# A change to a kernel

A Trainium2 kernel in raw Bass. Each change is traced through the code before it is run; then its result is given, and at the end why.

## The inputs

From the reference program:

~~~python
D_MODEL = 1024
BATCH = 1
SEQ = 512
DEPTH = 4
N_MIXERS = 3
EPS = 1e-6
CHUNK = 128
A_WIDTH = 2 * D_MODEL
A_GROUPS = 8
A_GROUP_DIM = A_WIDTH // A_GROUPS
HEAD_DIM = 128
B_HEADS = D_MODEL // HEAD_DIM
B_PATTERNS = ((128, 1), (512, 4), (2048, 16))
N_B_GROUPS = len(B_PATTERNS)
B_WIDTH = B_HEADS * HEAD_DIM
B_IN_WIDTH = 3 * N_B_GROUPS * B_WIDTH + B_WIDTH
ROPE_DIM = HEAD_DIM // 4
ROPE_THETA = 500000.0
POOL_SIZES = (2, 4, 8, 16)
N_POOL = len(POOL_SIZES)
C_WIDTH = 2 * D_MODEL
C_GROUP = C_WIDTH // N_POOL
N_A = (DEPTH + 2) // 3
N_B = (DEPTH + 1) // 3
N_C = DEPTH // 3
DEPTH_2 = 2
GRID_W = 64
CTX_LEN = 256
N_LAYERS_A = (DEPTH_2 + 2) // N_MIXERS
N_LAYERS_B = (DEPTH_2 + 1) // N_MIXERS
N_LAYERS_C = DEPTH_2 // N_MIXERS
N_MOD = 6
HEAD_DIM_2 = 64
N_HEADS = D_MODEL // (2 * HEAD_DIM_2)
V_HEAD_DIM = 2 * HEAD_DIM_2
Q_BLOCK = 128
ROPE_THETA_2 = 10000.0
D_FF = 4 * D_MODEL
HYENA_EMB_DIM = 33
HYENA_FILTER_ORDER = 64
HYENA_SHORT_WIDTH = 3
CONV_WIDTH = 31
def setup_inputs(seed=0):
    out = dict(first_inputs(seed))
    for name, value in second_inputs(seed + 1).items():
        if name != "x":
            out[name + "_2"] = value
    return out
def setup_inputs(seed=0):
    import zlib
    import numpy as np
    out = dict(_drawn_inputs(seed))
    spreads = {}
    factors = {'b_q_gain': 7.577,
     'b_k_gain': 6.677,
     'norm_mix_pre_2': 3.272,
     'norm_mix_post_2': 4.014,
     'norm_mlp_pre_2': 3.641,
     'norm_mlp_post_2': 4.183,
     'attn_lambda_2': 8.0,
     'attn_subln_2': 7.015,
     'hy_b_in_2': 5.621,
     'hy_b_short_2': 6.767,
     'hy_filt_freq_2': 5.085,
     'hy_b_out_2': 8.0}
    for name, (base, spread) in spreads.items():
        noise = np.random.default_rng([zlib.crc32(name.encode()), seed]).standard_normal(out[name].shape)
        drawn = base * np.exp(spread * noise) if base else spread * noise
        out[name] = jnp.asarray(drawn.astype(out[name].dtype))
    for name, factor in factors.items():
        out[name] = (out[name] * factor).astype(out[name].dtype)
    return out
~~~

## The kernel

This version passes the check below. Parts that the changes do not touch are left out, as marked.

~~~python
from contextlib import ExitStack
import numpy as np
import concourse.bass as bass
from concourse import mybir
F32 = mybir.dt.float32
F32R = mybir.dt.float32r
BF16 = mybir.dt.bfloat16
ALU = mybir.AluOpType
ACT = mybir.ActivationFunctionType
AX = mybir.AxisListType
P = 128
S = 512
D = 1024
KD = D // P
TT = S // P
# ... lines 16 to 20 left out
NEG = -1e30
# ... lines 22 to 29 left out
SWAP = [(i + 16) % 32 for i in range(32)]
# ... lines 31 to 50 left out
class Signal:
# ... lines 52 to 54 left out
    def did(self, *event):
        self.n += self.step
        self.at[event] = self.n
        return self.sem, self.step
    def also(self, *event):
        self.at[event] = self.n
    def of(self, *event):
        return self.sem, (self.counted[event] if self.counted is not None else 1)
    def now(self):
        return self.sem, max(self.n, 1)
class Silent:
    def then_inc(self, *a):
        return self
    def wait_ge(self, *a):
        return self
    def sem_inc(self, *a):
        return self
    def matmul(self, *a, **k):
        return self
    transpose = activation = tensor_tensor = tensor_scalar = scalar_tensor_tensor = tensor_copy = matmul
    reciprocal = memset = stream_shuffle = tensor_tensor_reduce = tensor_reduce = affine_select = dma_start = matmul
class Env:
    pass
B_UNITS = 8
def by_class(ap):
# ... lines 80 to 85 stand in the diff
    return ap.rearrange("a (r q n) -> a q r n", r=4, q=4)[:, q]
D_HEADS = 8
D_UNITS = D_HEADS * TT
FILTER_AT = {25 + 4 * half + t: (half, t) for half in range(2) for t in range(TT)}
H_PARTS = [(0, 0), (0, 1), (0, 2), (1, 0), (1, 1), (1, 2), (2, 1), (2, 2), (3, 1), (3, 2), (2, 0), (3, 0)]
# ... lines 91 to 101 left out
        for half in range(2):
# ... lines 103 to 146 left out
def setting(nc, ctx, I):
    E = Env()
    def sb(name, shape, dt=F32, st=ctx):
        return st.enter_context(nc.sbuf_tensor(name, shape, dt))
    def phase(*tensors):
        with ExitStack() as st:
            return [sb(n, s, d, st) for n, s, d in tensors]
    E.x = sb("x", [P, KD, S])
    E.Yh, E.Yl = phase(("Yh", [P, KD, S], F32R), ("Yl", [P, KD, S], F32R))
    _, E.hdX = phase(("overYl7", [P, 2 * KD - 1, S], F32), ("hdX", [64, S], F32))
    E.fY, = phase(("fY", [P, 2 * KD, S], F32))
    E.wtH, _, E.pwH = phase(("wtH", [P, TT, 512], F32), ("overY1", [P, TT, S], F32), ("pwH", [P, 4, S], F32))
    sb("overY", [P, 2 * KD, S])
# ... lines 160 to 166 stand in the diff
    E.sc2 = sb("sc2", [P, KD, 2])
# ... lines 168 to 174 stand in the diff
    E.psx = ctx.enter_context(nc.psum_tensor("psx", [P, 4, S], F32))
    E.psf = E.psx[:].rearrange("p b n -> p (b n)")
    E.tmpf = E.tmp[:].rearrange("p b n -> p (b n)")
    E.kspec = nc.dram_tensor("kspec", (2, TT, P, D), F32).ap()
    sb("line", [P, 16])
    with ExitStack() as over:
        E.Ah, E.Al = sb("Ah", [P, KD, S], F32R, over), sb("Al", [P, KD, S], F32R, over)
        E.stage, E.rows = phase(("stage", [P, TT, D], F32), ("rows", [P, 4, P], F32))
        E.vA, E.wsT, E.bA, E.szA, E.modw, E.macc, E.ssA, E.vst = phase(
            ("vA", [P, TT, AW], F32), ("wsT", [P, 8, P], F32), ("bA", [P, 8, P], F32), ("szA", [P, 2, S], F32),
            ("modw", [P, 2, 2, 512], F32), ("macc", [P, 512], F32), ("ssA", [P, 16], F32), ("vst", [P, 2, S], F32))
# ... lines 186 to 192 stand in the diff
        (E.QD1, E.KD1, E.VD1, E.QD0, E.KD0, E.VD0, E.Uh, E.Ul, E.PD, E.ropeD, E.stD, E.colF) = phase(
            ("QD1", [P, 2, S], F32), ("KD1", [P, 2, NK], F32), ("VD1", [P, TT + CT, 256], F32),
            ("QD0", [P, 2, S], F32), ("KD0", [P, 2, NK], F32), ("VD0", [P, TT + CT, 256], F32),
            ("Uh", [P, KD, CTX], F32R), ("Ul", [P, KD, CTX], F32R), ("PD", [P, 2, NK], F32),
            ("ropeD", [P, 2, S], F32), ("stD", [P, 24], F32), ("colF", [P, 16], F32))
        E.cst, E.xctx, E.csq, E.zF, E.kF, E.aF, E.hdF, E.w1F, E.w2F = phase(
            ("cst", [P, CT, D], F32), ("xctx", [P, KD, CTX], F32), ("csq", [P, 4, CTX], F32), ("zF", [33, S], F32),
            ("kF", [64, S], F32), ("aF", [64, S], F32), ("hdF", [64, 2, S], F32), ("w1F", [33, 64], F32), ("w2F", [64, 2, 64], F32))
        _, E.hsF, E.tabF = phase(("overD1", [P, 8, S], F32), ("hsF", [P, 2, 2, TT, 512], F32), ("tabF", [P, 2, TT, 256], F32))
        E.yt, = phase(("yt", [P, KD, S], F32))
        E.x0H, E.wH, _, E.uH = phase(("x0H", [P, KD, S], F32), ("wH", [P, KD, S], F32), ("over1", [P, 2, TT, 512], F32),
                                     ("uH", [P, 2, S + 2], F32))
    E.dlF, E.woF, E.decF, E.kcF = phase(("dlF", [P, D], F32), ("woF", [64, 2 * D], F32), ("decF", [P, 2, S], F32), ("kcF", [P, 2, 2, 512], F32))
    E.leave, = phase(("leave", [P, TT, D], F32))
    E.kS11, _, E.tabI, _, E.tabH, E.kS10, _, E.soH = phase(
        ("kS11", [P, 2, 2, 512], F32), ("overAh", [P, TT, S], F32), ("tabI", [P, 2, 2, 512], F32), ("over0", [P, TT + 2 * KD, S], F32),
        ("tabH", [P, 2, TT, 256], F32), ("kS10", [P, 2, 2, 512], F32), ("overu", [P, TT, 512], F32), ("soH", [P, 512], F32))
    _, E.sumH = phase(("over00", [P, 4 * KD + TT, S], F32), ("sumH", [P, 4, S], F32))
    E.kS0 = E.fY[:].rearrange("p (w h f) n -> p w h f n", w=2, h=2)[:, :, 1, :, :]
    E.p1D = E.rs[:].rearrange("p a n -> p (a n)")[:, 0:NK]
    E.wsr = E.vst[:].rearrange("p a n -> p (a n)").rearrange("p (g n) -> p g n", g=8)
    E.PT, E.gateB = (E.tmp, E.PTB), (E.sq[:, 0, :], E.szB[:])
    E.QD, E.KD, E.VD = (E.QD0, E.QD1), (E.KD0, E.KD1), (E.VD0, E.VD1)
    E.lamD = E.PD[:, 0, 0:256].rearrange("p (a n) -> p a n", a=4)
    E.panels, E.at = panels_of(I)
    E.I = I
# ... lines 219 to 231 left out
def pk(E, name, i):
    return E.PK[:, COL[name] + i:COL[name] + i + 1]
def shift(E, l, c, k, ctx=False):
# ... lines 235 to 237 left out
    E.signals = {n: Signal(s, step, counted and counted[n]) for n, (s, step) in sems.items()}
    E.T, E.X, E.HI, E.LO, E.A, E.V, E.G = (E.signals[n] for n in ("tile", "aux", "hi", "lo", "act", "dve", "pool"))
    E.RAW = [E.signals[f"raw{s}"] for s in range(SLOTS)]
    E.MODW = [E.signals["modw0"], E.signals["modw1"]]
    E.STK = [E.signals[f"stk{n}"] for n in range(4)]
# ... lines 243 to 260 left out
def pool_program(E, pool):
    A, V, G, HI, LO, X = E.A, E.V, E.G, E.HI, E.LO, E.X
    x, tmp = E.x, E.tmp
# ... lines 264 to 274 left out
    def norm(L, hi, lo, cols=S):
        for k in range(1, KD, 2):
            pool.wait_ge(*A.of("nh", L, k))
            pool.tensor_tensor(lo[:, k, :], tmp[:, k % 4, 0:cols], hi[:, k, :].bitcast(F32), ALU.subtract).then_inc(*G.did("h", L, k))
# ... lines 279 to 288 left out
        for half in range(2):
# ... lines 290 to 311 left out
    def rope(i, t):
        g, qk, f = t // 4, t // 2 % 2, t % 2
        q = (E.KB if qk else E.QB)[0:32, g, f, :]
        spare = E.acc[0:32, :] if t % 2 else tmp[0:32, 3, :]
        pool.wait_ge(*V.of("B", "swap", i, t))
        pool.tensor_tensor(q, q, E.ropeB[:, 0, :], ALU.mult).then_inc(*G.did("B", "cos", i, t))
        pool.wait_ge(*G.of("B", "cos", i, t))
        pool.wait_ge(*V.of("B", "rp", i, t))
        pool.tensor_tensor(q, q, spare, ALU.add).then_inc(*G.did("B", "rope", i, t))
# ... lines 321 to 330 left out
    def post(L, half=None):
        pool.wait_ge(*A.of("post_in", L))
        for k in range(1, KD, 2):
            pool.wait_ge(*(V.of("px", L, k - 3) if k >= 3 else V.of("pt", L, k)))
            pool.tensor_tensor(x[:, k, :], x[:, k, :], tmp[:, k % 4, :], ALU.add).then_inc(*G.did("px", L, k))
# ... lines 336 to 338 left out
    def folded(half, n):
# ... lines 340 to 345 left out
        pool.tensor_tensor(even, odd if w else even, even if w else odd, ALU.subtract).then_inc(*G.did("F", "kc", half, fi, w))
    def attention():
# ... lines 348 to 352 left out
        for half in range(2):
            for t in range(TT):
# ... lines 355 to 357 left out
                pool.tensor_tensor(E.hsF[:, half, 1, t, :], m1, m2, ALU.subtract).then_inc(*G.did("F", "hs", half, t))
        out("D", 0)
        post("D", 0)
    def mlp(L, half=None):
# ... lines 362 to 370 left out
    def hyena():
        norm("H", E.Ah, E.Al)
        def mirror(half, fi):
# ... lines 374 to 392 left out
            pool.tensor_tensor(mr, mr, t, ALU.subtract).then_inc(*G.did())
# ... lines 394 to 419 left out
    G.also("end", "D")
    mlp("M0", 1)
    G.also("end", "M0")
    hyena()
# ... lines 424 to 430 stand in the diff
    def into(b):
        if b in emptied:
            pe.wait_ge(*emptied[b])
    def begin(*name):
# ... lines 435 to 442 left out
    def part(W, p, k, c0, c1, kt):
        return W[:, p % SLOTS, :].rearrange("p (k n) -> p k n", k=kt)[:, k, c0:c1]
    def tile_f(p, n, hi, lo, b, event, emptied_by, ready=None, kt=KD, cols=S):
# ... lines 446 to 452 left out
        emptied[b] = emptied_by
# ... lines 454 to 460 left out
        emptied[b] = emptied_by
# ... lines 462 to 507 left out
    def norm_sums(L, before):
        into(6)
        awake(10)
        pe.wait_ge(*V.of("acc", before))
        rms_sum(E.acc[:], psx[:, 2, :], ("rsum", L), classes=(L == "B"))
        emptied[6] = A.of("rsq", L)
# ... lines 514 to 517 left out
        emptied[7] = V.of("nt", L, 7)
        awake(7)
    def square_sum(k, event, cols=S):
        pe.matmul(psx[:, 2, 0:cols], ones[:], sq[:, k % 2, 0:cols], start=(k == 0), stop=(k == KD - 1)).then_inc(*X.did(*event))
    def out(L, half, done=0):
# ... lines 523 to 530 left out
    def preamble():
        pe.wait_ge(*E.signals["ld_x"].of(TT - 1))
        pe.wait_ge(*E.signals["ld_ident"].of())
        pe.wait_ge(*V.of("ones"))
# ... lines 535 to 546 left out
        emptied[6] = A.of("rsq", "A0")
# ... lines 548 to 554 left out
        emptied[4] = V.of("PK")
        awake(24)
    def mixer_a(L, j, before):
# ... lines 558 to 588 left out
        for half in range(2):
            for q in range(4 * half, 4 * half + 4):
# ... lines 591 to 596 left out
                for f in range(2):
# ... lines 598 to 602 left out
                    emptied[4 + 2 * f] = V.of(L, "mixr", q, f)
# ... lines 604 to 608 left out
            if half:
                T.also("h_end", L)
                emptied[5] = V.of("mod", L)
            out(L, half)
    def mixer_b():
        QB, KB, VB, PB = E.QB, E.KB, E.VB, E.PB
        norm_sums("B", "A0")
# ... lines 616 to 624 stand in the diff
                p = E.at["B", "qk", i, g, w]
            else:
                p = begin("B", "qk", i, g, w)
            if i + t == 0:
                first_f("B", p, (0, 1), [("B", "qk", 0, n) for n in range(2)], [A.of("B", "cp", 0, n) for n in range(2)])
            elif i or t >= 2:
                tile_f(p, f, Ah, Al, t % 3, ("B", "qk", i, t), A.of("B", "cp", i, t))
            if f:
# ... lines 633 to 638 stand in the diff
            event = ("B", "v", i, g, u)
            tile_t(p, (2 * u, 2 * u + 1), Ah, Al, u, event, (V if g else A).of(*event))
            if u:
                used(p)
        def gate(i, f):
            p = E.at["B", "z", i] if f else begin("B", "z", i)
            tile_f(p, f, Ah, Al, f, ("B", "z", i, f), A.of("B", "zc", i, f))
            if f:
                used(p)
        def scores(i, u):
            hh, r = u // 4, u % 4
            b, c0 = 4 + u % 2, u % 4 * P
# ... lines 651 to 653 left out
            for q in range(4):
                t = max(q - 1, 0)
                pe.matmul(bank[b][32 * q:32 * q + 32, 0:256], QB[:, 0, hh, c0 + 32 * q:c0 + 32 * q + 32], near_keys(KB[:, 0, hh, :], t), start=True, stop=True)
            for g in (1, 2):
                m = pe.matmul(bank[b][:, (g + 1) * P:(g + 2) * P], QB[:, g, hh, c0:c0 + P], KB[:, g, hh, c0:c0 + P], start=True, stop=True)
            m.then_inc(*X.did("B", "s", i, u))
            emptied[b] = V.of("B", "sc", i, u)
# ... lines 661 to 679 left out
        def close(i, hh):
# ... lines 681 to 685 left out
            m.then_inc(*X.did("B", "pv", i, hh))
# ... lines 687 to 742 left out
        tile_f(E.at["B", "o", 0, 1], 1, Yh, Yl, 3, ("B", "o", 0, 3), V.of("B", "o", 0, 3))
# ... lines 744 to 767 left out
    def context(n):
# ... lines 769 to 787 left out
        if n in (1, 2):
            if n == 1:
                into(5)
            for k in range(4 * n - 4, 4 * n):
                pe.wait_ge(*A.of("U", "csq", k))
                pe.matmul(psx[:, 1, 0:CTX], ones[:], E.csq[:, k % 4, :], start=(k == 0), stop=(k == KD - 1)).then_inc(
# ... lines 794 to 808 left out
        emptied[b] = A.of("F", "odd" if e else "even", half, fi, w)
    def post(L, last, half=None):
# ... lines 811 to 814 left out
        pe.wait_ge(*V.of("acc", L))
# ... lines 816 to 820 left out
        emptied[7] = V.of("pt", L, 6)
# ... lines 822 to 831 left out
        emptied[6] = A.of("rsq", {"D": "M0", "M0": "H", "H": "M1"}[L])
        if half is None:
            awake(24)
    def attention():
# ... lines 836 to 935 left out
        def filt(half, t, r):
            c0 = half * 512
# ... lines 938 to 980 left out
    def mlp(L, last, half=None):
# ... lines 982 to 1097 left out
def act_program(E, act):
    T, X, A, V, G, HI, RAW, MODW, STK = E.T, E.X, E.A, E.V, E.G, E.HI, E.RAW, E.MODW, E.STK
    x, tmp, tmpf, sq, rc, rs, psx, psf, ps, eps, acc = E.x, E.tmp, E.tmpf, E.sq, E.rc, E.rs, E.psx, E.psf, E.ps, E.eps, E.acc
    Yh = E.Yh
    I = E.I
    def split(p):
        s = p % SLOTS
        act.wait_ge(*RAW[s].of(p))
        act.activation(E.Wh[:, s, :], E.Wr[:, s, :], ACT.Copy).then_inc(*HI.did(p))
# ... lines 1107 to 1115 left out
    def inverse(o, n_feat, done, event):
        act.wait_ge(*X.of(*done))
        act.activation(rc[:, 0, 0:TT], o[:, 0:TT], ACT.Sqrt, bias=eps[:, 0:1], scale=1.0 / n_feat).then_inc(*A.did(*event))
    def root(L, summed, cols=S):
        act.wait_ge(*X.of("summed", summed))
        act.activation(rs[:, 0, 0:cols], psx[:, 1 if L == "U" else 2, 0:cols], ACT.Sqrt, bias=eps[:, 0:1], scale=1.0 / D).then_inc(*A.did("rsq", L))
    def norm(L, hi, free, bias=None, summed=True, cols=S, half=None):
# ... lines 1123 to 1130 left out
        for k in range(KD):
            t = tmp[:, k % 4, 0:cols]
            act.wait_ge(*V.of("nt", L, k))
            if bias and k % 2:
                act.activation(hi[:, k, :], t, ACT.Identity, bias=bias(k)).then_inc(*A.did("nh0", L, k))
                act.activation(t, t, ACT.Identity, bias=bias(k)).then_inc(*A.did("nh", L, k))
            elif bias:
                act.activation(hi[:, k, :], t, ACT.Identity, bias=bias(k)).then_inc(*A.did("nh", L, k))
            else:
                act.activation(hi[:, k, :], t, ACT.Copy).then_inc(*A.did("nh", L, k))
        if half is not None:
            halves(half, 3)
    def out(L, half, squares, src, before):
        for n in range(4):
# ... lines 1145 to 1147 left out
            if n == 3 and squares and not beside:
                act.activation(rc[:, 1, 0:1], eps[:, 0:1], ACT.Sqrt).then_inc(*A.did())
            if squares:
                for f in range(2):
# ... lines 1152 to 1155 left out
                    act.activation(sq[:, c % 2, :], src[:, c, :], ACT.Square).then_inc(*A.did(L, "osq", c))
# ... lines 1157 to 1168 left out
    def preamble():
        act.dma_start(E.ident[:], I["k_ident"]).then_inc(*E.signals["ld_ident"].did())
# ... lines 1171 to 1177 left out
        act.wait_ge(*V.of("eps"))
        act.activation(rc[:, 1, 0:1], eps[:, 0:1], ACT.Sqrt).then_inc(*A.did())
        for k in range(KD):
# ... lines 1181 to 1183 left out
            act.activation(sq[:, k % 2, :], x[:, k, :], ACT.Square).then_inc(*A.did("xsq", k))
# ... lines 1185 to 1192 left out
    def mixer_a(L, j, before, y_before):
# ... lines 1194 to 1201 left out
        norm(L, E.Ah, before, summed=None if before else L)
# ... lines 1203 to 1232 left out
        act.activation(ssA[:, 12:16], ssA[:, 0:4], ACT.Sqrt, bias=eps[:, 0:1], scale=1.0 / AW).then_inc(*A.did(L, "vrms"))
        for half in range(2):
            for q in range(4 * half, 4 * half + 4):
                mod_load(q + 4, 0)
                mod_load(q + 4, 1)
                for f in range(2):
# ... lines 1239 to 1241 left out
                    elif f == 0:
# ... lines 1243 to 1249 left out
                for f in range(2):
# ... lines 1251 to 1254 left out
                    act.activation(Yh[:, (q % 4) * 2 + f, :], tmp[:, f, :], ACT.Copy).then_inc(*A.did(L, "yh", q, f))
                ahead(L, "u", q)
            if half and L == "A3":
                act.wait_ge(*X.of("modsum", L, 11, 0))
                act.dma_start(E.ropeD[:], I["k_ropeD"]).then_inc(*E.signals["ld_r"].did(0))
                act.dma_start(E.PD[:, 0, 0:256], I["attn_lambda_2"][0].rearrange("a n -> (a n)").partition_broadcast(P)).then_inc(*E.signals["ld_r"].did(1))
# ... lines 1261 to 1279 stand in the diff
                act.wait_ge(*X.of("B", "ssq", i, t - 2))
# ... lines 1281 to 1291 stand in the diff
            act.wait_ge(*T.of("B", "v", i, 0, u))
            for r in (2 * u, 2 * u + 1):
                for q in range(4):
                    m = act.activation(E.VB[32 * r:32 * r + 32, 0, q, :], ps[u][32 * q:32 * q + 32, r % 2 * 256:r % 2 * 256 + 256], ACT.Copy)
            m.then_inc(*A.did("B", "v", i, 0, u))
        def exp(i, u):
            act.wait_ge(*V.of("B", "nm", i, u))
            act.activation(PB[:, u % 2, :], PB[:, u % 2, :], ACT.Exp, bias=stB[:, u, 1:2], scale=scale,
                           accum_out=stB[:, u, 2:3]).then_inc(*A.did("B", "exp", i, u))
        def turned(i, u):
            act.wait_ge(*X.of("B", "flip", i, u))
            if u == 0:
                act.wait_ge(*V.of("B", "qk", i, 11))
                act.wait_ge(*G.of("B", "rope", i, 11))
            if u == 4 and i:
                act.wait_ge(*X.of("B", "pv", i - 1, 1))
            act.activation(E.PT[u // 4][:, u % 4, :], psx[:, 2 + u % 2, :], ACT.Copy).then_inc(*A.did("B", "fe", i, u))
        def gate_in(i, f):
            act.wait_ge(*T.of("B", "z", i, f))
            if f == 0:
                act.wait_ge(*X.of("B", "ssq", i, 10))
            elif i:
                act.wait_ge(*V.of("B", "y", 0, 2 * i - 1))
            act.activation(E.gateB[f], ps[f][:], ACT.Copy).then_inc(*A.did("B", "zc", i, f))
# ... lines 1316 to 1350 left out
    def y(i, hh):
# ... lines 1352 to 1354 left out
        act.activation(Yh[:, 2 * i + hh, :], E.gateB[hh], ACT.Copy).then_inc(*A.did("B", "yh", i, hh))
    def mixer_c():
# ... lines 1357 to 1360 left out
        for g in range(4):
            for n in range(2):
                for c in (2 * n, 2 * n + 1):
# ... lines 1364 to 1366 left out
                    act.activation(E.xcC[:, c % 2, 16:], ps[c][:], ACT.Copy).then_inc(*A.did("C", "xc", g, c))
# ... lines 1368 to 1372 left out
                    act.activation(E.Ch[:, c, :], tmp[:, c, :], ACT.Copy).then_inc(*A.did("C", "ch", g, c))
# ... lines 1374 to 1381 left out
            for c in range(4):
# ... lines 1383 to 1385 left out
                act.activation(Yh[:, (g % 2) * 4 + c, :], tmp[:, c, :], ACT.Copy).then_inc(*A.did("C", "yh", g, c))
# ... lines 1387 to 1403 left out
    def post(L, last, half=None):
# ... lines 1405 to 1408 left out
        for i, k in enumerate(POST_ORDER):
# ... lines 1410 to 1412 left out
            act.activation(sq[:, i % 2, :], x[:, k, :], ACT.Square).then_inc(*A.did("psq", L, i))
            if half is not None and i in (1, 4):
                halves(half, i // 3)
    def halves(half, n):
        fi, w = BESIDE[n]
        for e, o in ((0, "even"), (1, "odd")):
# ... lines 1419 to 1422 left out
            act.activation(spectrum(E, n)[:, 1 + e, :], psx[:, b - 4, :] if b >= 4 else ps[b][:], ACT.Copy).then_inc(*A.did("F", o, half, fi, w))
# ... lines 1424 to 1429 left out
    def attention():
        PD, stD, p1D = E.PD, E.stD, E.p1D
        gate("A3")
        act.activation(E.hdX[:], E.hdF[:, 0, :], ACT.Copy).then_inc(*A.did("F", "hdx"))
# ... lines 1434 to 1437 left out
        def tile(i, s):
# ... lines 1439 to 1441 left out
            if s < 2:
                act.wait_ge(*T.of("D", "q", i, s))
                act.activation(E.QD[i % 2][:, s, :], b, ACT.Copy).then_inc(*A.did("D", "q", i, s))
                if s == 1:
                    ahead("D", "q", i)
            elif s in (2, 4):
                f = s // 2 - 1
                act.wait_ge(*T.of("D", "kl", i, f))
                act.activation(E.KD[i % 2][:, f, CTX:], b, ACT.Copy).then_inc(*A.did("D", "kl", i, f))
# ... lines 1451 to 1464 left out
        def filt(half, t):
# ... lines 1466 to 1470 left out
            act.activation(E.decF[:, n % 2, :], E.dlF[:, half * 512:half * 512 + 512], ACT.Exp, scale=E.colF[:, 4 + t:5 + t]).then_inc(*A.did("F", "dec", half, t))
# ... lines 1472 to 1475 left out
        for n in range(D_UNITS + 3):
# ... lines 1477 to 1480 left out
            if n < D_UNITS:
                act.wait_ge(*X.of("D", "f0", n))
                if n >= 2:
                    act.wait_ge(*X.of("D", "pv", n - 2))
                act.activation(tmp[:, 2 * (n % 2), :], ps[0][:], ACT.Copy).then_inc(*A.did("D", "e0", n))
# ... lines 1486 to 1492 left out
            if 1 <= n <= D_UNITS and (n - 1) % TT == 3:
                h = (n - 1) // TT
                act.wait_ge(*X.of("D", "pv", n - 1))
                if h:
                    act.wait_ge(*V.of("D", "y", 0, h - 1))
                act.activation(sq[:, 0, :], ps[2][:], ACT.Square).then_inc(*A.did("D", "hs", h))
                act.activation(acc[:], ps[2][:], ACT.Copy).then_inc(*A.did("D", "hc", h))
# ... lines 1500 to 1502 left out
            if n >= 6 and (n - 3) % TT == 3:
                h = (n - 3) // TT
                act.wait_ge(*V.of("D", "yn", h))
                act.activation(Yh[:, h, :], acc[:], ACT.Copy).then_inc(*A.did("D", "yh", h))
# ... lines 1507 to 1511 left out
    def mlp(L, l, summed, last, half=None):
# ... lines 1513 to 1518 left out
        for iq in range(4):
            for n in range(4):
                for c in (2 * n, 2 * n + 1):
# ... lines 1522 to 1530 left out
                    act.activation(tmp[:, b, :], ps[b][:], ACT.Relu).then_inc(*A.did(L, "relu", iq, c))
# ... lines 1532 to 1536 left out
                    act.activation(Yh[:, c, :], tmp[:, b, :], ACT.Copy).then_inc(*A.did(L, "yh", iq, c))
# ... lines 1538 to 1545 left out
    def hyena():
# ... lines 1547 to 1551 left out
        def odd(half, fi):
# ... lines 1553 to 1556 left out
            act.activation(acc[:], co, ACT.Copy).then_inc(*A.did())
            act.activation(E.soH[:], so, ACT.Copy).then_inc(*A.did("H", "odd", half, fi))
# ... lines 1559 to 1563 left out
        for m, part in H_PARTS:
            for f in range(2):
# ... lines 1566 to 1569 left out
                act.activation((E.x0H[:, n, :], tmp[:, f, :], tmp[:, 2 + f, :])[part], ps[b][:], ACT.Identity,
                               bias=pk(E, "hy_b_short_2", part * KD + n), scale=pk(E, "hy_w_short_2", 3 * KD + part * KD + n)).then_inc(*A.did())
# ... lines 1572 to 1575 left out
                act.activation(E.uH[:, r, 1:S + 1], ps[b][:], ACT.Identity,
                               bias=pk(E, "hy_b_in_2", part * KD + 2 * m + f)).then_inc(*A.did("H", "u", m, part, f))
# ... lines 1578 to 1603 left out
        for half in range(2):
            for n in range(4):
# ... lines 1606 to 1608 left out
                act.activation(Yh[:, k, :].rearrange("p (i e) -> p e i", e=2),
                               (psx[:, b - 4, :] if b >= 4 else ps[b][:]).rearrange("p (e i) -> p e i", e=2), ACT.Copy).then_inc(*A.did("H", "yh", k))
        out("H", 0, True, E.yt, "H")
        post("H", False)
    def output():
        for q in range(2):
            for t in range(0, TT, 1 + q):
                act.wait_ge(*X.of("O", t, q))
                act.activation(E.leave[:, t, q * 512:(q + 1) * 512], (ps[3][:], psx[:, t, :])[t < 3] if q == 0 else ps[t][:], ACT.Copy).then_inc(*A.did("O", t, q))
# ... lines 1618 to 1637 left out
def dve_program(E, dve):
    T, X, A, V, G, MODW = E.T, E.X, E.A, E.V, E.G, E.MODW
    x, tmp, sq, rc, rs, psx, psf, ps, eps, acc, mod, GC, yt = (
# ... lines 1641 to 1647 left out
    def pinned():
        dve.sem_inc(E.pins, 1)
    def inverse(asked, event):
        dve.wait_ge(*A.of(*asked))
        dve.reciprocal(rc[:, 0, 0:TT], rc[:, 0, 0:TT]).then_inc(*V.did(*event))
    def root(L, cols=S):
        r = rs[:, 0, 0:cols]
        dve.wait_ge(*A.of("rsq", L))
        dve.reciprocal(r, r).then_inc(*V.did("rinv", L))
    def norm(L, gain, hi, lo, summed=True, src=x, cols=S, bias=None):
# ... lines 1658 to 1666 left out
        def low(k):
            dve.wait_ge(*A.of("nh", L, k))
            if bias:
                dve.scalar_tensor_tensor(lo[:, k, :], tmp[:, k % 4, 0:cols], bias(k), hi[:, k, :].bitcast(F32), ALU.add, ALU.subtract).then_inc(*V.did("h", L, k))
            else:
                dve.tensor_tensor(lo[:, k, :], tmp[:, k % 4, 0:cols], hi[:, k, :].bitcast(F32), ALU.subtract).then_inc(*V.did("h", L, k))
# ... lines 1673 to 1681 left out
    def out_x(L, half, final):
        if final:
            dve.wait_ge(*V.now())
            dve.memset(acc[:], 0.0).then_inc(*V.did("acc0", L))
# ... lines 1686 to 1697 left out
    def square(L, c):
        dve.wait_ge(*A.of(L, "osq", c))
        dve.wait_ge(*(V.of("acc1", L, c - 1) if c else V.of("acc0", L)))
        dve.tensor_tensor(acc[:], acc[:], sq[:, c % 2, :], ALU.add).then_inc(*V.did("acc1", L, c))
    def out_y(L, half, bias=None, add=None, squares=True):
        if squares:
            dve.wait_ge(*V.now())
            dve.memset(acc[:], 0.0).then_inc(*V.did("acc0", L))
        for c in range(8):
# ... lines 1707 to 1711 left out
            elif bias:
                dve.tensor_scalar(yt[:, c, :], p, pk(E, bias, c), None, ALU.add).then_inc(*V.did(L, "o", half, c))
# ... lines 1714 to 1717 left out
        if squares:
            V.also("acc", L)
    def low(src, k, hi_done, event):
        dve.wait_ge(*hi_done)
        dve.tensor_tensor(Yl[:, k, :], src, Yh[:, k, :].bitcast(F32), ALU.subtract).then_inc(*V.did(*event))
    def rope(q, cs, spare, event):
        t = spare[0:q.shape[0], :]
        pinned()
        dve.stream_shuffle(t, q, SWAP).then_inc(*V.did())
        dve.wait_ge(*V.now())
        dve.tensor_tensor(t, t, cs[:, 1, :], ALU.mult).then_inc(*V.did())
# ... lines 1729 to 1735 stand in the diff
            dve.tensor_copy(x[:, k, :], ps[k % 4][:]).then_inc(*V.did("x", k))
        dve.wait_ge(*X.of("PK"))
        dve.tensor_copy(E.PK[:], psx[:, 0, 0:NCOL]).then_inc(*V.did("PK"))
    def mixer_a(L, j, layer, before):
        vA, wsT, bA, szA, ssA, vst, macc, modw = E.vA, E.wsT, E.bA, E.szA, E.ssA, E.vst, E.macc, E.modw
# ... lines 1741 to 1743 left out
        norm(L, lambda k: pk(E, "norm_gain", layer * KD + k), E.Ah, E.Al, not before)
# ... lines 1745 to 1786 left out
        dve.reciprocal(rv, rv).then_inc(*V.did(L, "rv"))
        dve.wait_ge(*V.of(L, "rv"))
        for half in range(2):
            for q in range(4 * half, 4 * half + 4):
# ... lines 1791 to 1811 left out
                for f in range(2):
                    k = (q % 4) * 2 + f
                    low(tmp[:, f, :], k, A.of(L, "yh", q, f), (L, "y", half, k))
# ... lines 1815 to 1824 left out
            merged_gains()
    def mixer_b():
        QB, KB, VB, PB, stB, maskB, ropeB = E.QB, E.KB, E.VB, E.PB, E.stB, E.maskB, E.ropeB
        scale = 1.0 / float(np.sqrt(P))
# ... lines 1829 to 1855 stand in the diff
            g, u = n // 2, n % 2
            dve.wait_ge(*T.of("B", "v", i, g, u))
            dve.tensor_copy(VB[:, g, 2 * u:2 * u + 2, :], ps[u][:].rearrange("p (t n) -> p t n", t=2)).then_inc(*V.did("B", "v", i, g, u))
        def scores(i, u):
            dve.wait_ge(*X.of("B", "s", i, u))
            if u >= 2:
# ... lines 1862 to 1871 stand in the diff
            dve.reciprocal(stB[:, u, 3:4], stB[:, u, 2:3]).then_inc(*V.did("B", "rcp", i, u))
            dve.wait_ge(*V.of("B", "rcp", i, u))
            dve.tensor_scalar(PB[:, u % 2, :], PB[:, u % 2, :], stB[:, u, 3:4], None, ALU.mult).then_inc(*V.did("B", "pn", i, u))
        def y(i, hh):
            gate_ = E.gateB[hh]
            dve.wait_ge(*X.of("B", "pv", i, hh))
            dve.wait_ge(*A.of("B", "z", i, hh))
# ... lines 1879 to 1889 stand in the diff
                scores(i, n)
                weights(i, n)
            y(i, 0)
        y(3, 1)
        out_x("B", 0, True)
    def mixer_c():
# ... lines 1896 to 1899 left out
        norm("C", lambda k: pk(E, "norm_gain", 2 * KD + k), E.Ah, E.Al, False)
        dve.wait_ge(*E.signals["ld_c"].of())
        dve.wait_ge(*V.of("pads"))
        for g in range(4):
            for c in range(4):
                r = c % 2
                src = xcC[:, r, :]
                for step in range(g + 1):
                    dst = (s0C, s1C)[step % 2]
                    sh = 1 << step
                    dve.wait_ge(*(V.now() if step else A.of("C", "xc", g, c)))
                    dve.tensor_tensor(dst[:, 16:], src[:, 16:], src[:, 16 - sh:16 + S - sh], ALU.add).then_inc(*V.did())
                    src = dst
                dve.wait_ge(*V.now())
                dve.tensor_tensor(tmp[:, c, :], src[:, 16:], cntC[:, g, :], ALU.mult).then_inc(*V.did())
                dve.wait_ge(*V.now())
                dve.tensor_tensor(tmp[:, c, :], tmp[:, c, :], xcC[:, r, 16:], ALU.subtract).then_inc(*V.did("C", "xr", g, c))
                dve.wait_ge(*A.of("C", "ch", g, c))
                dve.tensor_tensor(Cl[:, c, :], tmp[:, c, :], Ch[:, c, :].bitcast(F32), ALU.subtract).then_inc(*V.did("C", "c", g, c))
# ... lines 1919 to 1927 left out
    def merged_gains():
# ... lines 1929 to 1938 left out
        dve.tensor_scalar(GC[:, 1, 4, 0:1], pk(E, "attn_subln_2", 0), 1.0 - LAM_INIT, None, ALU.mult).then_inc(*V.did("gains"))
        dve.wait_ge(*V.of("gains"))
    def context(c):
# ... lines 1942 to 1948 left out
        if n < 3:
# ... lines 1950 to 1956 left out
            dve.wait_ge(*V.now())
            dve.tensor_scalar(kF, kF, MAGIC, None, ALU.subtract).then_inc(*V.did())
            for part in (C1, C2, C3):
                dve.wait_ge(*V.now())
                dve.scalar_tensor_tensor(a, kF, -part, a, ALU.mult, ALU.add).then_inc(*V.did())
            dve.wait_ge(*V.now())
# ... lines 1963 to 1965 left out
    def post(L, which):
# ... lines 1967 to 1969 left out
        def scaled(k):
            if k >= 4 and k % 2:
                dve.wait_ge(*G.of("px", L, k - 4))
            dve.scalar_tensor_tensor(tmp[:, k % 4, :], yt[:, k, :], GC[:, l, which, k:k + 1], psx[:, 3, :], ALU.mult, ALU.mult).then_inc(*V.did("pt", L, k))
        scaled(1)
        for k in range(0, KD, 2):
# ... lines 1976 to 1979 left out
            dve.tensor_tensor(x[:, k, :], x[:, k, :], tmp[:, k % 4, :], ALU.add).then_inc(*V.did("px", L, k))
    def attention():
# ... lines 1982 to 1993 left out
        dve.scalar_tensor_tensor(nlam, stD[:, 19:20], -LAM_INIT, stD[:, 18:19], ALU.add, ALU.subtract).then_inc(*V.did("nlam"))
        dve.wait_ge(*V.of("nlam"))
        dve.wait_ge(*G.of("h", "U", 7))
        def turned(q, done, *event):
            dve.wait_ge(*done)
            dve.wait_ge(*V.now())
            t = rope(q, ropeD, sq[:, 1, :], ())
            dve.wait_ge(*V.now())
            dve.tensor_tensor(q, q, t, ALU.add).then_inc(*V.did(*event))
        def tile(i, s):
# ... lines 2004 to 2012 left out
            else:
                u = s - 5
                dve.wait_ge(*T.of("D", "v", i, u))
                if i >= 2:
                    dve.wait_ge(*X.of("D", "pv", 8 * i - 9))
                dve.tensor_copy(E.VD[i % 2][:, 2 * u:2 * u + 2, :], b.rearrange("p (t n) -> p t n", t=2)).then_inc(*V.did("D", "v", i, u))
        def maxima(g):
            o = 8 * (g % 2)
            dve.wait_ge(*X.of("D", "s", g))
            dve.tensor_reduce(stD[:, o:o + 2], psf.rearrange("p (a n) -> p a n", a=2)[:, :, 0:NK], AX.X, ALU.max).then_inc(*V.did())
            dve.wait_ge(*V.now())
            dve.tensor_scalar(stD[:, o + 2:o + 4], stD[:, o:o + 2], -0.125, None, ALU.mult).then_inc(*V.did("D", "nm", g))
        def weights(g):
            o = 8 * (g % 2)
            dve.wait_ge(*A.of("D", "exp", g, 1))
            dve.reciprocal(stD[:, o + 6:o + 8], stD[:, o + 4:o + 6]).then_inc(*V.did())
            dve.wait_ge(*V.now())
            dve.tensor_tensor(stD[:, o + 7:o + 8], stD[:, o + 7:o + 8], nlam, ALU.mult).then_inc(*V.did("D", "st", g))
        def combine(g):
# ... lines 2032 to 2035 left out
            dve.wait_ge(*V.now())
# ... lines 2037 to 2054 left out
        for n in range(D_UNITS + 3):
# ... lines 2056 to 2066 left out
            if n < D_UNITS:
                dve.wait_ge(*X.of("D", "f1", n))
                if n >= 2:
                    dve.wait_ge(*X.of("D", "pv", n - 2))
                dve.tensor_copy(tmp[:, 2 * (n % 2) + 1, 0:256], ps[1][:, 0:256]).then_inc(*V.did("D", "e1", n))
# ... lines 2072 to 2101 left out
    def hyena():
# ... lines 2103 to 2112 left out
        dve.wait_ge(*V.now())
# ... lines 2114 to 2124 left out
        def product(half, fi, banks):
# ... lines 2126 to 2132 left out
            if half + fi:
                dve.wait_ge(*G.of("H", "mirror", *((half, 0) if fi else (0, 1))))
                dve.wait_ge(*V.now())
            dve.tensor_tensor(sums[:, 2, :], se, so, ALU.subtract).then_inc(*V.did())
            dve.tensor_tensor(sums[:, 3, :], ce, co, ALU.subtract).then_inc(*V.did("H", "mirrored", half, fi))
            dve.wait_ge(*V.now())
# ... lines 2139 to 2151 left out
            dve.tensor_tensor(ce, ce, t, ALU.subtract).then_inc(*V.did())
# ... lines 2153 to 2190 left out
        for half in range(2):
# ... lines 2192 to 2227 left out
        E = setting(nc, ctx, I)
        E.out = out
        sems = {n: (ctx.enter_context(nc.semaphore(n)), step) for n, step in SIGNALS}
        E.pins = ctx.enter_context(nc.semaphore("pins"))
# ... lines 2232 to 2251 left out
def shape_constants():
# ... lines 2253 to 2285 left out
    turn = np.concatenate([np.arange(0, S, 2), np.arange(1, S, 2)])
# ... lines 2287 to 2312 left out
~~~

## The check

Each version is built for the chip and then run in the instruction-level simulator with its race detector on. The run must end, and the outputs must be finite and agree with the reference within bounds. A version can fail by a data race, a semaphore race, a deadlock, NaN or inf, wrong values, a read of memory that it has not written, or a refusal by the build. The simulator fills memory that was never written with NaN and refuses most reads of bytes that still belong to an earlier tile.

## Change 1, to the kernel above

~~~diff
--- before.py
+++ after.py
@@ -80,6 +80,8 @@
     return ap.rearrange("a (r n) -> a r n", r=4)
 def by_token(ap):
     return ap.rearrange("a (n r) -> a r n", r=4)
+def is_key(t):
+    return t // 2 % 2 == 1
 def near_keys(ap, t):
     return ap.rearrange("a (r q n) -> a q r n", r=4, q=4)[:, t:t + 2]
 def near(ap, q):
@@ -160,7 +162,8 @@
     E.Wr, = phase(("Wr", [P, SLOTS, 2048], F32))
     E.Wl = sb("Wl", [P, SLOTS, 2048], F32R)
     E.Wh = sb("Wh", [P, SLOTS, 2048], F32R)
-    E.ones, E.ident = sb("ones", [P, P]), sb("ident", [P, P])
+    E.onesR, E.ident = sb("onesR", [P, P], F32R), sb("ident", [P, P])
+    E.ones = E.onesR[:].bitcast(F32)
     E.PK = sb("PK", [P, NCOL])
     E.mod = sb("mod", [P, 112])
     E.GC = sb("GC", [P, 2, 5, KD])
@@ -168,7 +171,9 @@
     E.eps = sb("eps", [P, 2])
     E.acc = sb("acc", [P, S])
     E.rc = sb("rc", [P, 2, TT])
+    E.rsR, = phase(("rsR", [P, 2, S], F32R))
     E.rs = sb("rs", [P, 2, S])
+    E.sqR, = phase(("sqR", [P, 2, S], F32R))
     E.sq = sb("sq", [P, 2, S])
     E.tmp = sb("tmp", [P, 4, S])
     E.ps = [ctx.enter_context(nc.psum_tensor(f"ps{b}", [P, S], F32)) for b in range(4)]
@@ -186,7 +191,7 @@
         E.QB, E.KB, E.VB, E.maskB, E.PB, E.ropeB, E.stB, E.PTB, E.szB = phase(
             ("QB", [P, 3, 2, S], F32), ("KB", [P, 3, 2, S], F32), ("VB", [P, 3, TT, 256], F32),
             ("maskB", [P, 4, 512], BF16), ("PB", [P, 2, 512], F32), ("ropeB", [32, 2, S], F32),
-            ("stB", [P, B_UNITS, 4], F32), ("PTB", [P, 4, 512], F32), ("szB", [P, S], F32))
+            ("stB", [P, B_UNITS + 6, 4], F32), ("PTB", [P, 4, 512], F32), ("szB", [P, S], F32))
         E.xcC, E.s0C, E.s1C, E.Ch, E.Cl, E.szC, E.cntC = phase(
             ("xcC", [P, 2, S + 16], F32), ("s0C", [P, S + 16], F32), ("s1C", [P, S + 16], F32),
             ("Ch", [P, 4, S], F32R), ("Cl", [P, 4, S], F32R), ("szC", [P, 4, S], F32), ("cntC", [P, 4, S], F32))
@@ -424,7 +429,7 @@
     mlp("M1")
 def pe_program(E, pe):
     T, X, A, V, G, LO = E.T, E.X, E.A, E.V, E.G, E.LO
-    x, tmp, tmpf, sq, rc, ones, ident, psx, psf = E.x, E.tmp, E.tmpf, E.sq, E.rc, E.ones, E.ident, E.psx, E.psf
+    x, tmp, tmpf, sq, rc, rs, ones, ident, psx, psf = E.x, E.tmp, E.tmpf, E.sq, E.rc, E.rs, E.ones, E.ident, E.psx, E.psf
     Ah, Al, Yh, Yl = E.Ah, E.Al, E.Yh, E.Yl
     bank = [E.ps[b][:] for b in range(4)] + [psx[:, b, :] for b in range(4)]
     emptied = {}
@@ -616,9 +621,21 @@
         def ssq(i, t):
             r = t % 2
             into(4 + r)
-            pe.wait_ge(*A.of("B", "sq", i, t))
-            pe.matmul(psx[:, r, :], ones[:], sq[:, r, :], start=True, stop=True).then_inc(*X.did("B", "ssq", i, t))
-            emptied[4 + r] = A.of("B", "sqrt", i, t)
+            if is_key(t):
+                pe.wait_ge(*V.of("B", "sl", i, t))
+                for half in (E.rsR, E.sqR):
+                    m = pe.matmul(psx[:, r, :], E.onesR[:], half[:, r, :], start=(half is E.rsR), stop=(half is E.sqR))
+                emptied[4 + r] = A.of("B", "sqrt", i, t)
+            else:
+                pe.wait_ge(*A.of("B", "sq", i, t))
+                for q in range(TT):
+                    m = pe.matmul(psx[32 * q:32 * q + 32, r, 0:P], ones[:, 0:32], sq[:, r, q * P:(q + 1) * P], start=True, stop=True)
+                emptied[4 + r] = V.of("B", "rq", i, t)
+            m.then_inc(*X.did("B", "ssq", i, t))
+        def columns(i, t):
+            r = t % 2
+            pe.wait_ge(*A.of("B", "sqrt", i, t))
+            pe.transpose(psx[:, r, P:2 * P], rs[:, r, 0:P], ident[:]).then_inc(*X.did("B", "rt", i, t))
         def qk(i, t):
             g, w, f = t // 4, t // 2 % 2, t % 2
             if f:
@@ -633,6 +650,8 @@
                 used(p)
             if t:
                 ssq(i, t - 1)
+            if t >= 2 and not is_key(t - 2):
+                columns(i, t - 2)
         def value(i, n):
             g, u = n // 2, n % 2
             p = E.at["B", "v", i, g] if u else begin("B", "v", i, g)
@@ -1261,19 +1280,20 @@
             out(L, half, half == 1, x, before)
     def mixer_b():
         PB, stB, ropeB = E.PB, E.stB, E.ropeB
-        qf = E.QB[:].rearrange("p a b n -> p (a b n)")
+        kf = E.KB[:].rearrange("p a b n -> p (a b n)")
         LDB = E.signals["ld_b"]
         scale = 1.0 / float(np.sqrt(P))
         gate("A0")
-        act.dma_start(qf[:, 0:4 * 512], I["k_maskB"]).then_inc(*LDB.did(0))
+        act.dma_start(kf[:, 0:4 * 512], I["k_maskB"]).then_inc(*LDB.did(0))
         act.dma_start(ropeB[:], I["k_ropeB"]).then_inc(*LDB.did(1))
         norm("B", E.Ah, "A0", summed=None)
         def sqrt(i, t):
             r = t % 2
+            n = S if is_key(t) else P
             act.wait_ge(*X.of("B", "ssq", i, t))
-            if t >= 2:
+            if t >= 2 and not is_key(t):
                 act.wait_ge(*V.of("B", "qk", i, t - 2))
-            act.activation(rs[:, r, :], psx[:, r, :], ACT.Sqrt, bias=eps[:, 0:1], scale=1.0 / P).then_inc(*A.did("B", "sqrt", i, t))
+            act.activation(rs[:, r, 0:n], psx[:, r, 0:n], ACT.Sqrt, bias=eps[:, 0:1], scale=1.0 / P).then_inc(*A.did("B", "sqrt", i, t))
         def qk(i, t):
             act.wait_ge(*T.of("B", "qk", i, t))
             if t >= 2:
@@ -1281,11 +1301,20 @@
             elif i:
                 act.wait_ge(*V.of("B", "y", 0, 2 * (i - 1)))
             act.activation(sq[:, t % 2, :], ps[t % 3][:], ACT.Square).then_inc(*A.did("B", "sq", i, t))
-            if t >= 3:
-                act.wait_ge(*V.of("B", "qk", i, t - 3))
-            elif i:
-                act.wait_ge(*X.of("B", "pv", i - 1, 0))
-            act.activation(tmp[:, t % 3, :], ps[t % 3][:], ACT.Copy).then_inc(*A.did("B", "cp", i, t))
+            if is_key(t):
+                n = t // 4 * 2 + t % 2
+                act.wait_ge(*A.of("B", "sq", i, t))
+                act.wait_ge(*X.of("B", "rt", i, t - 2))
+                act.activation(E.rsR[:, t % 2, :], sq[:, t % 2, :], ACT.Copy).then_inc(*A.did("B", "sh", i, t))
+                if n >= 3:
+                    act.wait_ge(*V.of("B", "qk", i, t - (5 if t % 2 else 7)))
+                elif i:
+                    act.wait_ge(*X.of("B", "pv", i - 1, 0))
+                act.activation(tmp[:, n % 3, :], ps[t % 3][:], ACT.Copy).then_inc(*A.did("B", "cp", i, t))
+            else:
+                if i and t == 0:
+                    act.wait_ge(*X.of("B", "s", i - 1, 7))
+                act.activation(E.QB[:, t // 4, t % 2, :], ps[t % 3][:], ACT.Identity, scale=pk(E, "b_q_gain", t // 4)).then_inc(*A.did("B", "cp", i, t))
             if t % 2 == 0:
                 ahead("B", "qk", i, t // 4, t // 2 % 2)
         def value(i, u):
@@ -1729,7 +1758,9 @@
         dve.tensor_tensor(q, q, cs[:, 0, :], ALU.mult).then_inc(*V.did(*event))
         return t
     def preamble():
-        dve.memset(E.ones[:], 1.0).then_inc(*V.did("ones"))
+        dve.memset(E.acc[:], 1.0).then_inc(*V.did())
+        dve.wait_ge(*V.now())
+        dve.tensor_copy(E.onesR[:], E.acc[:, 0:P]).then_inc(*V.did("ones"))
         dve.memset(eps[:], EPS).then_inc(*V.did("eps"))
         for k in range(KD):
             dve.wait_ge(*X.of("x_t", k))
@@ -1829,27 +1860,35 @@
         gate("A0")
         norm("B", lambda k: pk(E, "norm_gain", KD + k), E.Ah, E.Al, False)
         dve.wait_ge(*E.signals["ld_b"].of(1))
-        dve.tensor_copy(maskB[:].rearrange("p r n -> p (r n)"), QB[:].rearrange("p a b n -> p (a b n)")[:, 0:4 * 512]).then_inc(*V.did("mask"))
+        dve.tensor_copy(maskB[:].rearrange("p r n -> p (r n)"), KB[:].rearrange("p a b n -> p (a b n)")[:, 0:4 * 512]).then_inc(*V.did("mask"))
         dve.wait_ge(*V.of("mask"))
-        def rest(i, t):
-            g, qk, f, r = t // 4, t // 2 % 2, t % 2, t % 2
-            dst = (KB if qk else QB)[:, g, f, :]
+        def square_low(i, t):
+            r = t % 2
+            dve.wait_ge(*A.of("B", "sh", i, t))
+            dve.tensor_tensor(E.sqR[:, r, :], sq[:, r, :], E.rsR[:, r, :].bitcast(F32), ALU.subtract).then_inc(*V.did("B", "sl", i, t))
+        def rq(g, f):
+            return stB[:, B_UNITS + 2 * g + f, :]
+        def rate(i, t):
+            dve.wait_ge(*X.of("B", "rt", i, t))
+            dve.reciprocal(rq(t // 4, t % 2), psx[:, t % 2, P:2 * P].rearrange("p (q n) -> p q n", q=TT)[:, :, 0]).then_inc(*V.did("B", "rq", i, t))
+        def scaled(i, t):
+            n, r = t // 4 * 2 + t % 2, t % 2
             dve.wait_ge(*A.of("B", "sqrt", i, t))
             dve.reciprocal(rs[:, r, :], rs[:, r, :]).then_inc(*V.did())
             dve.wait_ge(*V.now())
             dve.wait_ge(*A.of("B", "cp", i, t))
-            if i and t == 0:
-                dve.wait_ge(*X.of("B", "s", i - 1, 7))
-            dve.scalar_tensor_tensor(dst, tmp[:, t % 3, :], pk(E, "b_k_gain" if qk else "b_q_gain", g), rs[:, r, :],
+            dve.scalar_tensor_tensor(KB[:, t // 4, t % 2, :], tmp[:, n % 3, :], pk(E, "b_k_gain", t // 4), rs[:, r, :],
                                      ALU.mult, ALU.mult).then_inc(*V.did("B", "qk", i, t))
-            dve.wait_ge(*V.of("B", "qk", i, t))
+        def turn(i, t):
+            dst = (KB if is_key(t) else QB)[0:32, t // 4, t % 2, :]
+            dve.wait_ge(*(V.of("B", "qk", i, t) if is_key(t) else A.of("B", "cp", i, t)))
             if t >= 2:
                 dve.wait_ge(*G.of("B", "rope", i, t - 2))
             elif i and t == 0:
                 dve.wait_ge(*X.of("B", "pv", i - 1, 0))
-            swapped = (acc if r else tmp[:, 3, :])[0:32, :]
+            swapped = (acc if t % 2 else tmp[:, 3, :])[0:32, :]
             pinned()
-            dve.stream_shuffle(swapped, dst[0:32, :], SWAP).then_inc(*V.did("B", "swap", i, t))
+            dve.stream_shuffle(swapped, dst, SWAP).then_inc(*V.did("B", "swap", i, t))
             dve.wait_ge(*V.of("B", "swap", i, t))
             dve.tensor_tensor(swapped, swapped, ropeB[:, 1, :], ALU.mult).then_inc(*V.did("B", "rp", i, t))
         def value(i, n):
@@ -1862,10 +1901,14 @@
                 dve.wait_ge(*X.of("B", "flip", i, u - 2))
             elif i:
                 dve.wait_ge(*X.of("B", "flip", i - 1, 6 + u))
-            pinned()
-            dve.tensor_tensor_reduce(PB[:, u % 2, :], psx[:, u % 2, :], maskB[:, u % 4, :], 1.0, 10 * NEG,
-                                     ALU.add, ALU.max, stB[:, u, 0:1]).then_inc(*V.did("B", "sc", i, u))
+            if u % 4 == 0:
+                dve.wait_ge(*V.of("B", "rq", i, 8 + u // 4))
+            for g, c0, c1 in ((0, 0, 256), (1, 256, 384), (2, 384, 512)):
+                dve.scalar_tensor_tensor(PB[:, u % 2, c0:c1], psx[:, u % 2, c0:c1], rq(g, u // 4)[:, u % 4:u % 4 + 1], maskB[:, u % 4, c0:c1],
+                                         ALU.mult, ALU.add).then_inc(*V.did("B", "sc", i, u))
             dve.wait_ge(*V.of("B", "sc", i, u))
+            dve.tensor_reduce(stB[:, u, 0:1], PB[:, u % 2, :], AX.X, ALU.max).then_inc(*V.did("B", "mx", i, u))
+            dve.wait_ge(*V.of("B", "mx", i, u))
             dve.tensor_scalar(stB[:, u, 1:2], stB[:, u, 0:1], -scale, None, ALU.mult).then_inc(*V.did("B", "nm", i, u))
         def weights(i, u):
             dve.wait_ge(*A.of("B", "exp", i, u))
@@ -1879,11 +1922,19 @@
             dve.tensor_tensor(gate_, ps[2 + hh][:], gate_, ALU.mult).then_inc(*V.did("B", "yz", i, hh))
             low(gate_, 2 * i + hh, A.of("B", "yh", i, hh), ("B", "y", 0, 2 * i + hh))
         for i in range(4):
-            for t in range(11):
-                rest(i, t)
-                if i and t == 1:
+            for t in range(13):
+                if t < 12:
+                    if is_key(t):
+                        square_low(i, t)
+                    else:
+                        turn(i, t)
+                if t and is_key(t - 1):
+                    scaled(i, t - 1)
+                    turn(i, t - 1)
+                if 2 <= t and not is_key(t - 2):
+                    rate(i, t - 2)
+                if i and t == 2:
                     y(i - 1, 1)
-            rest(i, 11)
             for n in range(B_UNITS):
                 if n < 4:
                     value(i, n + 2)
~~~

### Trace

1. The hunks in order.
   - `is_key(t)` is true for t = 2, 3, 6, 7, 10, 11.
   - `ones` becomes an F32 view of `onesR`. `rsR` and `sqR` are F32R aliases under `rs` and `sq`.
   - `stB` grows from 8 to 14 rows (96 bytes per partition).
   - PE `ssq` splits into a key form (hi plus lo, F32R) and a query form (four 32-partition outputs). `columns` transposes `rs` into `psx[:, r, P:2P]`, and `qk` calls it.
   - The ACT mask DMA goes to KB. `sqrt` is narrower for queries. `qk` writes rsR and tmp for keys, and QB for queries.
   - The DVE preamble fills acc, then onesR. The mask is read from KB. `rest` becomes `square_low`, `rate`, `scaled` and `turn`.
   - Scores use three `scalar_tensor_tensor` plus a `tensor_reduce`. The DVE loop runs to 13, and `y(i - 1, 1)` moves to t == 2.

2. Do the aliases line up? `phase` closes its stack before `sb("rs", [P, 2, S])`, and the sizes are equal at 4096 bytes. `rsR` therefore sits exactly on `rs`, and `sqR` on `sq`. The space growth is small.

3. Is `onesR` written before it is read? acc gets 1.0, `V.now()` is waited on, and the copy signals "ones". PE waits for `V.of("ones")`. The F32R output comes from a DVE write, and 1.0 is exact. Slicing an AP as `ones[:, 0:32]` matches how `psf` is used.

4. Query arithmetic. The matmul q writes `psx[32q:32q+32, r, 0:P]`, so partition 32q+j, column n holds the sum for token 128q+n. Each `start=True` covers one quadrant only, the zero region that the Trainium skill's PSUM page gives. ACT takes the root of all 128 partitions by 128 columns. The transpose puts token 128q+n at partition n, column P+32q+j, and `[:, :, 0]` of the q-split view is [P, 4]. In `scores`, partition n is column c0+n with c0 = (u%4)*P for g = 1, 2, and 32q+j does the same for g = 0. `rq(g, u // 4)[:, u % 4]` is that token. The gain is per feature and is applied before rope, while the rate is per token, so it commutes with rope. The largest row is 8+4+1 = 13 of 14.

5. Bank order on 4+r for query t. `ssq(t)` signals, ACT `sqrt(t)` reads, PE `columns` waits for `A.of("B", "sqrt", i, t)`, and DVE `rate` waits for "rt". The next `ssq(t+2)` goes through `into`, which waits for `V.of("B", "rq", i, t)`. No two engines hold the bank together. The reciprocal has one PSUM input, legal on VectorE.

6. Key buffers. `sh(t)` writes rs row r. Its last user is the transpose of t-2, closed by `X.of("B", "rt", i, t - 2)`: pairs 2/0, 3/1, 6/4, 7/5, 10/8, 11/9. `square_low` is in place after "sh". PE waits for "sl", and the key `sqrt` overwrites rs only after X "ssq". A query `sqrt(4)` waits for V "qk" 2, `sqrt(5)` for 3, `sqrt(8)` for 6 and `sqrt(9)` for 7. All of these are keys, so the event still exists. For `sqrt(i, 0)` with i > 0, `scaled(i-1, 10)` precedes the DVE "nm" events that ACT's `exp` has waited for.

7. The tmp ring for keys has n = 0..5 at t = 2, 3, 6, 7, 10, 11. n = 3 (t 7) waits for qk 2, n = 4 (t 10) for qk 3, and n = 5 (t 11) for qk 6. Those are n-3 each time. n < 3 with i > 0 waits for pv(i-1, 0).

8. QB and KB. ACT waits for `X.of("B", "s", i - 1, 7)` at t = 0 before rewriting QB, and later queries follow on the same queue. DVE no longer has that wait before it rewrites KB, but its own `scores(i-1, 7)` waited for the same event. The mask is read from KB and "mask" is waited for before `scaled(0, 2)`. QB no longer holds the mask when ACT writes it early. The PE score waits are left out. The printed `rope` waits for swap, and `turn` waits for cp, so a rope wait covers ACT's QB write.

9. Does DVE order deadlock? By hand:
   - t=2: low 2, rate 0.
   - t=3: low 3, scaled 2, turn 2, rate 1.
   - t=4: turn 4, then scaled 3 and turn 3.

   Turn 4 comes before turn 3. It waits for rope 2, which is already enabled, and pool's rope 3 then waits for swap 3. Turn 5 waits for rope 3, available by then. Middle: t=8 has turn 8 (rope 6), then turn 7 (rope 5). Last: t=11 has low 11, scaled 10, turn 10 (rope 8), rate 9, and t=12 has scaled 11 and turn 11 (rope 9). The spare alternates by parity and each reuse waits for rope t-2.

10. Cross-engine cycle at t=3. ACT sh 3 needs rt 1. PE issues tile 3, ssq 2 (sl 2, rq 0), then columns 1 (sqrt 1). sl 2 and rq 0 are DVE t=2, and sqrt 1 must be on ACT ahead of sh 3. The ACT loop is left out. With sqrt(t-1) after qk(t) there is no cycle, and t=7 and 11 repeat this. A lag of two would hang, but nothing printed shows one.

11. `y(i - 1, 1)` now follows low 2 and rate 0. Low 2 needs ACT's qk(2). If ACT's matching `y` stood before qk(2), ACT would wait for "yz" and a cycle would close. The old DVE order had `rest(i, 1)` ahead of y, which needs sqrt(1). If sqrt(t-1) stands after qk(t), that already put ACT's y after qk(2). This rests on unseen placement but is consistent with the passing version.

12. Scores. `did` is called three times with one event and keeps the last count, so "sc" means all three writes. The ranges 0:256, 256:384 and 384:512 cover the row. The mask is added after scaling, which gives the old sum. The BF16 mask and the [P,1] F32 scalar are legal. The max is over the whole row after "sc", and "mx" is waited for. Latest rates are 8 and 9, and the wait at u = 0 and 4 covers earlier groups by count. The `pinned()` call left with the fused reduce, and no wait on `pins` is printed.

13. Precision. Hi plus lo of the square against exact ones loses only the residual's rounding. The transpose is F32 throughout.

14. Nothing printed fails. The riskiest new access is `sh` overwriting `rs` beneath PE's transpose, closed by the "rt" wait. The remaining doubt is a hang through the unseen ACT order, then a build rule on F32R or a hidden use of a query's "qk" event. The forecast is a pass.

Verdict before the run: it passes the check (chance of passing: 77 in 100).

### Result

The version passed the check. It also gave the right result on a Trainium2 chip.

## Why change 1 passed

A near version failed with a data race:

~~~text
RaceCondition: Single-core race (core 0)
WRITE(QB) without proper synchronization with prior op READ(QB) which is DVE instruction #317, but this WRITE is only synchronized with DVE instructions through #316.
Prior Instruction I-21680 : DVE TensorCopy wait:S[ld_b]>=32 out=[dt.bfloat16@maskB_set:[[2048, 128], [1, 2048]]] in=[dt.float32@QB_set:[[3072, 128], [1, 2048]]]  update:S[dve]++1
Current Instruction I-18077 : ACT Activation out=[dt.float32@QB_set:[[3072, 128], [1, 512]]] in=[dt.float32@ps0_set:[[512, 128], [1, 512]], 0, dt.float32@PK_set+80:[[399, 128], [1, 1]], 0] func=ActivationFunctionType.Identity  update:S[act]++1
~~~

From that version to this one:

~~~diff
--- before.py
+++ after.py
@@ -163,6 +163,6 @@
     E.Wl = sb("Wl", [P, SLOTS, 2048], F32R)
     E.Wh = sb("Wh", [P, SLOTS, 2048], F32R)
-    E.onesR, = phase(("onesR", [P, P], F32R))
-    E.ones, E.ident = sb("ones", [P, P]), sb("ident", [P, P])
+    E.onesR, E.ident = sb("onesR", [P, P], F32R), sb("ident", [P, P])
+    E.ones = E.onesR[:].bitcast(F32)
     E.PK = sb("PK", [P, NCOL])
     E.mod = sb("mod", [P, 112])
@@ -1281,9 +1281,9 @@
     def mixer_b():
         PB, stB, ropeB = E.PB, E.stB, E.ropeB
-        qf = E.QB[:].rearrange("p a b n -> p (a b n)")
+        kf = E.KB[:].rearrange("p a b n -> p (a b n)")
         LDB = E.signals["ld_b"]
         scale = 1.0 / float(np.sqrt(P))
         gate("A0")
-        act.dma_start(qf[:, 0:4 * 512], I["k_maskB"]).then_inc(*LDB.did(0))
+        act.dma_start(kf[:, 0:4 * 512], I["k_maskB"]).then_inc(*LDB.did(0))
         act.dma_start(ropeB[:], I["k_ropeB"]).then_inc(*LDB.did(1))
         norm("B", E.Ah, "A0", summed=None)
@@ -1759,5 +1759,7 @@
         return t
     def preamble():
-        dve.memset(E.ones[:], 1.0).then_inc(*V.did("ones"))
+        dve.memset(E.acc[:], 1.0).then_inc(*V.did())
+        dve.wait_ge(*V.now())
+        dve.tensor_copy(E.onesR[:], E.acc[:, 0:P]).then_inc(*V.did("ones"))
         dve.memset(eps[:], EPS).then_inc(*V.did("eps"))
         for k in range(KD):
@@ -1859,10 +1861,10 @@
         norm("B", lambda k: pk(E, "norm_gain", KD + k), E.Ah, E.Al, False)
         dve.wait_ge(*E.signals["ld_b"].of(1))
-        dve.tensor_copy(maskB[:].rearrange("p r n -> p (r n)"), QB[:].rearrange("p a b n -> p (a b n)")[:, 0:4 * 512]).then_inc(*V.did("mask"))
+        dve.tensor_copy(maskB[:].rearrange("p r n -> p (r n)"), KB[:].rearrange("p a b n -> p (a b n)")[:, 0:4 * 512]).then_inc(*V.did("mask"))
         dve.wait_ge(*V.of("mask"))
         def square_low(i, t):
             r = t % 2
             dve.wait_ge(*A.of("B", "sh", i, t))
-            dve.tensor_tensor(E.sqR[:, r, :], sq[:, r, :], rs[:, r, :], ALU.subtract).then_inc(*V.did("B", "sl", i, t))
+            dve.tensor_tensor(E.sqR[:, r, :], sq[:, r, :], E.rsR[:, r, :].bitcast(F32), ALU.subtract).then_inc(*V.did("B", "sl", i, t))
         def rq(g, f):
             return stB[:, B_UNITS + 2 * g + f, :]
~~~

The weak place is the staging area for the mask. ACT now writes queries straight into QB: `act.activation(E.QB[:, t // 4, t % 2, :], ...)`. At i = 0, t = 0 it has waited for the PE tile, but nothing printed makes it wait for "mask".

In the near version the mask was staged in QB. The message names that pair: DVE TensorCopy #317 reads 2048 columns of QB into maskB, and ACT writes QB's first 512 from ps0, synchronized with DVE only through #316.

Here `kf` sends the DMA to KB, and the copy reads KB. KB's first compute writer printed is DVE's `scaled(0, 2)`, issued after `dve.wait_ge(*V.of("mask"))`, so the mask has been read. The blamed ACT write still stands, but it now touches no mask bytes. The kernel before the change was safe with QB because DVE's own `rest` wrote it after that wait.

The deciding rule comes from the message: a write needs synchronization with the prior read on another engine. The skill's overview agrees that engines are ordered only through semaphores. The `onesR` aliasing and the `rs` to `rsR` read also differ between the versions; their separate effect was not run. The version also gave the right result on the chip.

The trace in hindsight. The forecast was right. Step 8 decided it: "QB no longer holds the mask when ACT writes it early", with the "mask" wait before `scaled(0, 2)`. Step 14 ranked another access, the `rs` overwrite, as riskiest; the near run points to the mask.

Step 9 is false in "each reuse waits for rope t-2": `turn` does so only for t >= 2. With i > 0, t = 0 waits for "pv" and t = 1 has no such wait.

Steps 8, 10 and 11 rested on left-out score waits and ACT order. The pass settles, for the simulator, the doubts about a hang, about F32R operands and about a hidden use of a query's "qk" event. The chip result supports the values there.

To carry over. When a buffer's writer moves to another engine, list every earlier use of those bytes, staging of constants included, and check that the new writer waits for it or that the staging sits in a buffer whose writer does.
